# A change to a kernel

A Trainium2 kernel in raw Bass. Each change is traced through the code before it is run; then its result is given, and at the end why.

## The inputs

From the reference program:

~~~python
D_MODEL = 1024
BATCH = 1
SEQ = 256
DEPTH = 1
CTX_LEN = 256
GRID_W = 64
N_HEADS = 8
HEAD_DIM = 64
D_ATTN = N_HEADS * 2 * HEAD_DIM
D_HYENA = D_MODEL
SHORT_CONV = 3
FILTER_EMB = 33
FILTER_ORDER = 64
DECAY_TARGET = 1e-2
FAST_DECAY_PCT = 0.3
SLOW_DECAY_PCT = 1.5
D_FF = 2816
ROPE_THETA = 10000.0
Q_BLOCK = 128
N_MOD = 9
N_PROJ = 3 * D_HYENA + 3 * D_ATTN + 2 * D_MODEL
SPLITS = (3 * D_HYENA, 3 * D_HYENA + D_ATTN, 3 * D_HYENA + 2 * D_ATTN, 3 * D_HYENA + 3 * D_ATTN)
EPS = 1e-6
RWKV_HEAD = 64
RWKV_HEADS = 8
RWKV_DIM = RWKV_HEADS * RWKV_HEAD
W_LORA = 64
A_LORA = 64
G_LORA = 128
DECAY_SCALE = math.exp(-0.5)
LNX_EPS = 64e-5
ATT_HEADS = 8
ATT_KV_HEADS = 2
ATT_HEAD = 64
ATT_DIM = ATT_HEADS * ATT_HEAD
KV_DIM = ATT_KV_HEADS * ATT_HEAD
WINDOW = 128
BLOCK = 128
NEG_INF = -1e30
N_EXPERTS = 16
CAPACITY_FACTOR = 2
EXPERT_FF = 1024
NORM_EPS = 1e-6
RWKV_COLS = 3 * RWKV_DIM + G_LORA + 2 * W_LORA + 2 * A_LORA
_drawn_inputs = setup_inputs
def setup_inputs(seed=0):
    out = dict(first_inputs(seed))
    for name, value in second_inputs(seed + 1).items():
        if name != "x":
            out[name + "_2"] = value
    return out
def setup_inputs(seed=0):
    import zlib
    import numpy as np
    out = dict(_drawn_inputs(seed))
    spreads = {}
    factors = {'norm_g': 3.218,
     'hy_conv_b': 47.46,
     'filt_b1': 5.152,
     'filt_b2': 4.894,
     'filt_b3': 3.166,
     'filt_freq': 8.0,
     'lambda_q1': 5.025,
     'lambda_k1': 7.134,
     'subln_g': 92.349,
     'w_up_f_2': 3.54,
     'w_up_b_2': 3.886,
     'k_k_2': 200.0,
     'ln_x_b_2': 7.825,
     'attn_sink_2': 14.864,
     'a_up_f_2': 2.703,
     'a_up_b_2': 2.935,
     'k_a_2': 3.783,
     'ln_x_w_2': 2.955}
    for name, (base, spread) in spreads.items():
        noise = np.random.default_rng([zlib.crc32(name.encode()), seed]).standard_normal(out[name].shape)
        drawn = base * np.exp(spread * noise) if base else spread * noise
        out[name] = jnp.asarray(drawn.astype(out[name].dtype))
    for name, factor in factors.items():
        out[name] = (out[name] * factor).astype(out[name].dtype)
    return out
~~~

## The kernel

This version passes the check below. Parts that the changes do not touch are left out, as marked.

~~~python
import math
import numpy as np
import concourse.bass as bass
from concourse import mybir
from contextlib import ExitStack
P = 128
D = 1024
T = 256
KD = D // P
D_FF = 2816
FT = D_FF // P
N_MOD = 9
HEADS = 8
# ... lines 14 to 37 left out
H = P // 2
# ... lines 39 to 45 left out
US_K, US_R, US_V, US_G = 2, 6, 10, 14
COLS = [("b_ada", 72), ("g", 48), ("cw0", 24), ("cw1", 24), ("cw2", 24), ("cb", 24), ("hyb", 8), ("subg", 1),
        ("fb", 3), ("ffreq", 1), ("lam", 4), ("nmix", 8), ("mup", 15), ("mun", 15), ("w0", 8), ("a0", 8),
        ("kk", 4), ("ka", 4), ("rk", 4), ("lnw", 4), ("lnb", 4), ("nffn", 8), ("nfin", 8), ("sink", 8)]
# ... lines 50 to 63 left out
def _rot(n, banks=(0, 1, 2, 3)):
    return {b: len(range(i, n, len(banks))) for i, b in enumerate(banks)}
# ... lines 66 to 74 left out
for _s in range(2):
    STAGES += [(f"am{_s}", {2: 6, 6: 6}), (f"inv{_s}", {0: 5, 3: 5, 1: 5, 5: 5}),
               (f"wv{_s}", {0: 1, 3: 1, **({7: 1, 5: 1} if _s else {})}), *(() if _s else (("bq1", {5: 1, 6: 1, 0: 1, 3: 1}),)), (f"far{_s}", {1: 1, 2: 1}),
               (f"tail{_s}", {6: 2 - _s, 3: 1, 0: 1, 5: 1, 1: 1 - _s, 7: 2})]
# ... lines 79 to 88 left out
OUT_SUMS = {r: i for i, r in enumerate((1, 3, 5, 7, 9, 11))}
X_SUMS = {r: i for i, r in enumerate((0, 2, 4, 6, 8, 10, 12, 13, 14))}
BEFORE = {r: (list(fam)[i - 1] if i else None) for fam in (OUT_SUMS, X_SUMS) for r, i in fam.items()}
def pair_count(at, a, b=0):
    i, q_ = at
    return a * q_ + b if i is None else i * (4 * a) + (a * (2 + q_) + b)
def set_count(at, a, b=0):
    i, q_ = at
# ... lines 97 to 103 left out
def nth(at, a=1, b=0):
# ... lines 105 to 109 left out
def gate2_at(t):
    return (f"tail{t // 2}", 7, t % 2) if t < 4 else ("gates2", 2 + t % 2, t // 2 - 2)
AQ_BANKS = (7, 5, 6, 0, 1, 2)
BQ_AT = {(0, 0): ((0, 0), (1, 0)), (0, 1): ((3, 0), (7, 0)), (1, 0): ((5, 0), (6, 0)), (1, 1): ((0, 0), (3, 0))}
FILL_BANKS = (2, 6)
U_BANKS = (6, 3)
WV_BANKS = (((0,), (3,)), ((0, 7), (3, 5)))
# ... lines 117 to 172 left out
        for par in range(2):
# ... lines 174 to 204 left out
def out_slabs(w):
    b = blocks(w)
    out = np.zeros((KD // 2, OUT_STEPS, 16, P, P), b.dtype)
    for p in range(KD // 2):
        for c in range(OUT_STEPS):
            ks = list(out_step(c))
            for n, (o, lo) in enumerate(((0, 0), (0, OUT_HALF), (1, 0), (1, OUT_HALF))):
# ... lines 212 to 221 left out
def lay_out(inp):
# ... lines 223 to 268 left out
    parts = {
# ... lines 270 to 277 left out
        "kk": cols(g["k_k_2"][0]), "ka": cols(g["k_a_2"][0]), "rk": cols(g["r_k_2"][0].reshape(-1)),
# ... lines 279 to 296 left out
def build(nc, dram, out_dram):
# ... lines 298 to 301 left out
    mult, add, sub, mx_op, mn_op = ALU.mult, ALU.add, ALU.subtract, ALU.max, ALU.min
    ds = bass.ds
    ctx = ExitStack()
    with ctx:
# ... lines 306 to 312 left out
        def page(at, words, a=None):
# ... lines 314 to 345 left out
        def c(name, j=0, n=1):
            return col_sb[:, COL0[name] + j:COL0[name] + j + n]
# ... lines 348 to 440 left out
        US = page(8, 15 * 256, 256)
# ... lines 442 to 459 left out
        QQ = page(15, 4096, 128)
        KT = page(17, 2048, 128)
        BT = page(18, 2048, 128)
        AM = page(19, 16 * 384, 384)
        AM_KQ, AM_KR, AM_BR = 0, P, 2 * P
        XT = page(4, 1024, H)
        EB = page(4.5, 1024, H)
        Vtok = page(5, 1024, 512)
# ... lines 468 to 475 left out
        nU = [page(11.75, 512, 64), page(11.25, 512, 64)]
        toks = page(12, 2048, 512)
        rkk = US[:, US_K:US_K + 4, :]
# ... lines 479 to 508 left out
        state_v = sq[:, 0:512].rearrange("p (d j n) -> p d j n", d=2, n=64)
# ... lines 510 to 514 left out
        ps = [ctx.enter_context(nc.psum_tensor(f"bank{i}", [P, 512], fp32)) for i in range(8)]
# ... lines 516 to 605 left out
        rk_step = sem("rk_step")
# ... lines 607 to 642 left out
        def take(pe, stage, b, k):
            v = FILLS[stage][b] + k
            if not (isinstance(v, int) and v == 0):
                pe.wait_ge(evac[b], v)
# ... lines 647 to 692 left out
        def _(sp):
# ... lines 694 to 759 left out
            for j, used in enumerate((3, 4, 5, 7)):
# ... lines 761 to 768 left out
            for n, (lo, hi) in enumerate(((0, 4), (4, 6), (6, 7), (7, 8))):
# ... lines 770 to 772 left out
            for n, q_ in enumerate((1, 2, 0, 3)):
                if q_:
                    sp.wait_ge(out_ready, q_)
                else:
                    sp.wait_ge(out_pool, 1)
                sp.dma_start(out_dram[:, 512 * q_:512 * q_ + 512], page(6 + q_ / 4, 512)).then_inc(out_stored, 16)
            sp.wait_ge(out_stored, 64)
        @block.gpsimd
        def _(pool):
            nc.gpsimd.memset(cond_s[:, :], 0.0).then_inc(zeros_set, 1)
            nc.gpsimd.memset(eps[:, 0:1], EPS).then_inc(zeros_set, 1)
            nc.gpsimd.memset(eps[:, 1:2], LNX_EPS).then_inc(zeros_set, 1)
            nc.gpsimd.memset(fh[:, 0:T], 0.0).then_inc(zeros_set, 1)
            def sum_squares(r, n, terms=KD):
                _, _, at = sums(r)
                acc = sum_slot(r, n)
                for j in range(1, terms):
                    pool.wait_ge(xsum_ready, KD * at + j + 1)
                    if j > 1:
                        pool.wait_ge(xsum_used, 7 * at + j)
                    ins = nc.gpsimd.tensor_tensor(acc, square_slot(r, 0, n) if j == 1 else acc, square_slot(r, j, n), add)
                    if j < KD - 1:
                        ins.then_inc(xsum_used, 2 if j == 1 else 1)
                    else:
                        ins.then_inc(xacc_ready, 1)
            sum_squares(0, 512)
            w = ring[0]
            pool.wait_ge(slab_loaded[0], 16)
            nc.gpsimd.tensor_tensor(in_s1[0], w[:, 8:12, :], w[:, 12:16, :], add).then_inc(ws_ready, 1)
            pool.wait_ge(ws_ready, 1)
            nc.gpsimd.tensor_tensor(in_s2[0], in_s1[0], w[:, 0:4, :], sub).then_inc(ws_ready, 1)
            nc.gpsimd.tensor_tensor(w[:, 8:12, :], w[:, 0:4, :], w[:, 8:12, :], sub).then_inc(ws_ready, 1)
            pool.wait_ge(ws_ready, 2)
            nc.gpsimd.tensor_tensor(in_s4[0], w[:, 4:8, :], in_s2[0], sub).then_inc(ws_ready, 1)
            sum_squares(2, T)
            sum_squares(4, T)
            pool.wait_ge(h_ready, 3 * KD)
            nc.gpsimd.tensor_tensor(kv_t1, kv_t3, h1[:, 0:4, 0:T], sub).then_inc(ht_ready, 1)
            nc.gpsimd.tensor_tensor(kv_t3, h1[:, 4:8, T:2 * T], kv_t3, sub).then_inc(ht_ready, 1)
            pool.wait_ge(ht_ready, 7)
            nc.gpsimd.tensor_tensor(kv_t2, h1[:, 4:8, T:2 * T], kv_t1, sub).then_inc(ht_ready, 1)
            pool.wait_ge(ht_ready, 9)
            nc.gpsimd.tensor_tensor(kv_t4, h1[:, 4:8, 0:T], kv_t2, sub).then_inc(ht_ready, 1)
            for n in range(8):
                slab, s, made = SLAB0["k"] + n, n % 2, 4 * (FT + OUT_SUMMED) + 4 * n
                w0, w1, w2, w3 = kv_blocks(n)
                pool.wait_ge(slab_loaded[slab % RING], 16 * (slab // RING + 1))
                if n > 1:
                    pool.wait_ge(ws_used, FT + OUT_SUMMED + n - 1)
                nc.gpsimd.tensor_tensor(kv_s1[s], w2, w3, add).then_inc(ws_ready, 1)
                pool.wait_ge(ws_ready, made + 1)
                nc.gpsimd.tensor_tensor(kv_s2[s], kv_s1[s], w0, sub).then_inc(ws_ready, 1)
                nc.gpsimd.tensor_tensor(w2, w0, w2, sub).then_inc(ws_ready, 1)
                pool.wait_ge(ws_ready, made + 2)
                nc.gpsimd.tensor_tensor(kv_s4[s], w1, kv_s2[s], sub).then_inc(ws_ready, 1)
            pool.wait_ge(y_ready, 4)
            t1, t2, t3, t4 = (gate_tok[:, 4 * n:4 * n + 4, :] for n in range(4))
            first, second = slice(0, P), slice(P, T)
            nc.gpsimd.tensor_tensor(t1, h1[:, 0:4, second], h1[:, 0:4, first], sub).then_inc(tt_ready, 1)
            nc.gpsimd.tensor_tensor(t3, h1[:, 4:8, second], h1[:, 0:4, second], sub).then_inc(tt_ready, 1)
            pool.wait_ge(tt_ready, 1)
            nc.gpsimd.tensor_tensor(t2, h1[:, 4:8, second], t1, sub).then_inc(tt_ready, 1)
            pool.wait_ge(tt_ready, 3)
            nc.gpsimd.tensor_tensor(t4, h1[:, 4:8, first], t2, sub).then_inc(tt_ready, 1)
            for r in (6, 8, 10, 12):
                sum_squares(r, P)
            kd256 = page(4, 2048, 256)
            pool.wait_ge(mu_ready, 1)
            for n in range(4, 8):
                evacuated(pool, "lora", *lora_at(n))
            for d in range(2):
                for j in range(4):
                    nc.gpsimd.tensor_scalar(kd256[:, 4 * d + j, :], iclr[:, 4 * d + j, :], c("ka", j), tiny[:, 28 + j:29 + j],
                                            mult, add).then_inc(kd_scaled, 1)
            pool.wait_ge(kkr_ready, 1)
            for d in range(2):
                pool.wait_ge(kd_scaled, 4 * d + 4)
                nc.gpsimd.tensor_tensor(kd256[:, 4 * d:4 * d + 4, :], kd256[:, 4 * d:4 * d + 4, :], US[:, US_K:US_K + 4, :], mult)\
                    .then_inc(kd_ready, 1)
            for t in range(US_R, US_R + 4):
                evacuated(pool, "shift", *shift_at(t))
# ... lines 854 to 865 stand in the diff
                                        level[:, N_LEV * d + lv:N_LEV * d + lv + 1, :].to_broadcast([P, 8, H]), mult)\
                    .then_inc(nl_ready, 1)
            pool.wait_ge(keys_ready, 2)
            for s in range(2):
                for d in range(2):
                    if s:
                        got(pool, "inv0", 3 * d, 4)
                    if d == 0:
                        for par in range(2):
                            evacuated(pool, f"bq{s}", *BQ_AT[s, 0][par])
                    else:
                        pool.wait_ge(ad_ready, s + 1)
                    level_part(s, d, 0)
                for lv in range(1, N_LEV):
                    for d in range(2):
                        if lv == 1:
                            pool.wait_ge(x_init, 2 * s + d + 1)
                        else:
                            got(pool, f"inv{s}", 3 * d, lv - 2)
                        level_part(s, d, lv)
# ... lines 886 to 891 stand in the diff
            got(pool, "batt", 7, 0)
            nc.gpsimd.tensor_tensor(gdiag, ident.unsqueeze(1).to_broadcast([P, KD, P]),
                                    c("nffn", 0, 8).unsqueeze(2).to_broadcast([P, KD, P]), mult).then_inc(router_ready, 1)
            sum_squares(13, P, KD - 1)
            sum_squares(14, P, KD - 1)
            evacuated(pool, "moe", 2, 3 * N_GROUPS + 1)
            pool.wait_ge(fin_scaled, 2)
            nc.gpsimd.tensor_tensor(outb[:, 0:2, :], outb[:, 0:2, :], sd[:, 0:T].unsqueeze(1).to_broadcast([P, 2, T]), mult)\
                .then_inc(out_pool, 1)
        @block.tensor
        def _(pe):
            mm = nc.tensor.matmul
            st = Stream(pe, slab_loaded, slab_started, ring, RING)
            def product(out, k_tiles, rhs, last_sem=None, norm=None, arrived=None):
                for k in range(k_tiles):
                    if norm is not None:
                        pe.wait_ge(h_ready, KD * norm + k + 1)
                    if arrived is not None:
                        arrived(k)
                    w, first = st.block()
                    ins = mm(out, lhsT=w, rhs=rhs(k), start=k == 0, stop=k == k_tiles - 1)
                    if first:
                        ins.then_inc(slab_started, 1)
                if last_sem is not None:
                    ins.then_inc(last_sem, 1)
            def stat(r, j, n):
                ready, used, at = sums(r)
                pe.wait_ge(ready, KD * at + j + 1)
                if j == 0:
                    pe.wait_ge(evac[4], norm_fill(r))
                mm(ps[4][:, 0:n], lhsT=ones, rhs=square_slot(r, j, n), start=j == 0, stop=j == 7)\
                    .then_inc(used if j < 7 else full[4], 1)
            def stat_of_sum(r, n):
                pe.wait_ge(oacc_ready if r in OUT_SUMS else xacc_ready, sums(r)[2] + 1)
                if r:
                    pe.wait_ge(evac[4], norm_fill(r))
                mm(ps[4][:, 0:n], lhsT=ones, rhs=sum_slot(r, n), start=True, stop=True).then_inc(full[4], 1)
            def tiles(stage, count, k_tiles, rhs, n=T, norm=None, after=None):
                for t in range(count):
                    b = t % 4
                    take(pe, stage, b, t // 4)
                    product(ps[b][:, 0:n], k_tiles, rhs, full[b], norm if t == 0 else None)
                    if after:
                        after(t)
            def ada_sums(stage, k, kp):
                if kp == 0:
                    take(pe, stage, 7, k)
                pe.wait_ge(head_in[4 * k + kp], 16)
                slab = head_flat[4 * k + kp]
                for q_ in range(4):
                    half, par = q_ // 2, q_ % 2
                    ins = mm(ps[7][32 * q_:32 * q_ + 32, :], lhsT=cond_v[:, 2 * kp + par, :],
                             rhs=slab[:, par * D + half * 512:par * D + half * 512 + 512],
                             start=kp == 0, stop=kp == KD // 2 - 1)
                if kp == KD // 2 - 1:
                    ins.then_inc(full[7], 1)
            def ada_columns(stage, k, k_rows):
                evacuated(pe, stage, 7, k_rows)
                take(pe, stage, 6, k)
                for j in range(4):
                    ins = mm(ps[6][:, 4 * j:4 * j + 4], lhsT=ada_rows[k][:, j * P:j * P + P], rhs=adasel,
                             start=True, stop=True)
                ins.then_inc(full[6], 1)
            def sine_layer(n):
                take(pe, "mlp", 5, n)
                if n == 0:
                    mm(ps[5][0:64, 0:T], lhsT=filt[0:33, 0:64], rhs=zT[0:33, :], start=True, stop=True)\
                        .then_inc(full[5], 1)
                else:
                    pe.wait_ge(sin_ready, n)
                    rows = 64 * n
                    mm(ps[5][0:rows, 0:T], lhsT=filt[:, 64 * n:64 * n + rows], rhs=fh[0:64, 0:T], start=True, stop=True)\
                        .then_inc(full[5], 1)
            def keep_busy(n):
                mm(ps[3][:, 0:n], lhsT=ones, rhs=small[:, 0:n], start=True, stop=True)
            pe.wait_ge(filters_in, 32)
            sine_layer(0)
            pe.wait_ge(consts_in, 16)
            keep_busy(480)
            sine_layer(1)
# ... lines 972 to 1346 left out
            def half_tiles(stage, norm, after):
                held = []
                for half in range(2):
                    for t, b in enumerate(EARLY):
# ... lines 1351 to 1396 left out
            def lora_up(n):
# ... lines 1398 to 1400 left out
                for q_ in range(2):
                    j = 2 * half + q_
                    ins = mm(ps[b][:, q_ * T:q_ * T + T],
                             lhsT=lora[64 * d:64 * d + 64, which * 512 + j * P:which * 512 + j * P + P],
                             rhs=US[64 * d:64 * d + 64, which, :], start=True, stop=True)
# ... lines 1406 to 1431 left out
            for ch in range(2):
                to_tokens(5 + ch, 0, lambda j: US[:, US_V + j, ch * P:ch * P + P])
            def own_products(s):
                for d in range(2):
                    for par in range(2):
                        take(pe, f"bq{s}", *BQ_AT[s, d][par])
                    ch = d if s == 0 else 1 - d
                    for j in range(4):
                        row = 8 * d + 2 * j + ch
                        for par, q_ in ((0, 0), (1, 1), (0, 1), (1, 0)):
                            b, r64, o64 = BQ_AT[s, d][par][0], slice(H * par, H * par + H), slice(H * q_, H * q_ + H)
                            ins = mm(ps[b][o64, H * j:H * j + H], lhsT=BT[r64, row, o64], rhs=QQ[r64, 2 * row, o64],
                                     start=True, stop=True)
                            if d == 0 and j == 3 and q_ != par:
                                ins.then_inc(full[b], 1)
                for j in range(4):
                    for d, par in ((0, 0), (1, 1), (0, 1), (1, 0)):
                        row = 8 * d + 2 * j + (d if s == 0 else 1 - d)
                        b, r64 = BQ_AT[s, 1][par][0], slice(H * par, H * par + H)
                        k64, o64 = (slice(0, H), slice(H, P))[::1 - 2 * d]
                        ins = mm(ps[b][k64, T + H * j:T + H * j + H], lhsT=BT[r64, row, k64], rhs=QQ[r64, 2 * row, o64],
                                 start=True, stop=True)
                        if j == 3 and d != par:
                            ins.then_inc(full[b], 1)
            pe.wait_ge(keys_ready, 1)
            own_products(0)
            bl = [st.block() for _ in range(KD)]
            take(pe, "aq", AQ_BANKS[5], 0)
            for tt in range(2):
                for k in range(KD):
                    ins = mm(ps[AQ_BANKS[5]][:, tt * P:tt * P + P], lhsT=h[:, k, tt * P:tt * P + P], rhs=bl[k][0],
                             start=k == 0, stop=k == KD - 1)
                    if tt == 0 and bl[k][1]:
                        ins.then_inc(slab_started, 1)
            ins.then_inc(full[AQ_BANKS[5]], 1)
            pe.wait_ge(keys_ready, 2)
            keys_to_tokens(0)
            keys_to_tokens(1)
            pe.wait_ge(keys_ready, 3)
            def gate2(t, lo=0, hi=KD):
                stage, b, use = gate2_at(t)
                if lo == 0:
                    take(pe, stage, b, use)
                for k in range(lo, hi):
                    w, first = st.block()
                    ins = mm(ps[b][:, 0:T], lhsT=w, rhs=h[:, k, :], start=k == 0, stop=k == KD - 1)
                    if first:
                        ins.then_inc(slab_started, 1)
                if hi == KD:
                    ins.then_inc(full[b], 1)
            lo64, hi64 = slice(0, H), slice(H, P)
            def pair_products(s, p):
                d = p // 2 if p < 4 else p - 4
                ch = d if s == 0 else 1 - d
                for b in FILL_BANKS:
                    take(pe, f"am{s}", b, p)
                for j in range(2 * (p % 2), 2 * (p % 2) + 2) if p < 4 else range(4):
                    row = 8 * d + 2 * j + ch
                    for par, r64 in enumerate((lo64, hi64)):
                        b = FILL_BANKS[par]
                        if p < 4:
                            o = j % 2 * T
                            ins = mm(ps[b][:, o:o + T], lhsT=KT[r64, row, :], rhs=QQw[r64, row, :], start=True, stop=True)
                            last = j % 2 == 1
                        else:
                            ins = mm(ps[b][:, j * P:j * P + P], lhsT=BT[r64, row, :], rhs=QQ[r64, 2 * row + 1, :], start=True, stop=True)
                            last = j == 3
                        if last:
                            ins.then_inc(full[b], 1)
            def wanted_values(s):
                for b in FILL_BANKS:
                    evacuated(pe, f"am{s}", b, 3)
                if s == 0:
                    for d in range(2):
                        take(pe, "wv0", WV_BANKS[0][d][0], 0)
                    for hd in range(HEADS):
                        for d, near in enumerate((lo64, hi64)):
                            mm(ps[WV_BANKS[0][d][0]][near, 64 * hd:64 * hd + 64], lhsT=AM[near, 8 * d + hd, near],
                               rhs=Vtok[near, d, 64 * hd:64 * hd + 64], start=True, stop=True)
                    for hd in range(HEADS):
                        for d, far in enumerate((hi64, lo64)):
                            b = WV_BANKS[0][d][0]
                            ins = mm(ps[b][far, 64 * hd:64 * hd + 64], lhsT=AM[:, 8 * d + hd, far],
                                     rhs=Vtok[:, d, 64 * hd:64 * hd + 64], start=True, stop=True)
                            if hd == HEADS - 1:
                                ins.then_inc(full[b], 1)
                    return
                evacuated(pe, "tail0", 1, 0)
                evacuated(pe, "tail0", 6, 1)
# ... lines 1521 to 1537 stand in the diff
                    for hd in range(HEADS):
                        for q_ in range(2):
                            r64 = slice(H * q_, H * q_ + H)
                            ins = mm(out[r64, H * hd:H * hd + H], lhsT=lhs[r64, 8 * d + hd, :],
                                     rhs=rhs[r64, 8 * d + hd, :], start=True, stop=True)
                    return ins
                pair_products(s, 0)
                for lv in range(1, N_LEV):
                    for d in range(2):
                        b = 3 * d
                        pe.wait_ge(nl_ready, s * 2 * N_LEV + lv * 2 + d + 1)
                        if lv == 1:
                            pe.wait_ge(x_first, 2 * s + d + 1)
                        else:
                            evacuated(pe, f"inv{s}", (1, 5)[d], lv - 2)
                        take(pe, f"inv{s}", b, lv - 1)
                        diagonal(ps[b], d, NL, Xw).then_inc(full[b], 1)
                    for d in range(2):
                        b, bx = 3 * d, (1, 5)[d]
                        evacuated(pe, f"inv{s}", b, lv - 1)
                        if lv > 1:
                            pe.wait_ge(xt_ready, turned_back(s, lv - 1, d))
                        take(pe, f"inv{s}", bx, lv - 1)
                        diagonal(ps[bx], d, XT, Pw).then_inc(full[bx], 1)
                    pair_products(s, lv)
                wanted_values(s)
                for par in range(2):
                    evacuated(pe, f"bq{s}", *BQ_AT[s, 1][par])
                for d in range(2):
                    evacuated(pe, f"inv{s}", (1, 5)[d], 4)
                take(pe, f"far{s}", 1, 0)
                for hd in range(HEADS):
                    for d in range(2):
                        r64, o64 = (lo64, hi64)[::1 - 2 * d]
                        ins = mm(ps[1][o64, H * hd:H * hd + H], lhsT=FB[s][r64, hd, :],
                                 rhs=Xw[r64, 8 * d + hd, :], start=True, stop=True)
                ins.then_inc(full[1], 1)
                if s == 0:
                    own_products(1)
                else:
                    gate2(2, 0, 4)
                evacuated(pe, f"far{s}", 1, 0)
                for d in range(2):
                    pe.wait_ge(xt_ready, turned_back(s, N_LEV - 1, d))
                take(pe, f"far{s}", 2, 0)
                for hd in range(HEADS):
                    for d in range(2):
                        r64, o64 = (hi64, lo64)[::1 - 2 * d]
                        ins = mm(ps[2][o64, H * hd:H * hd + H], lhsT=PF[r64, hd, :],
                                 rhs=XT[r64, 8 * d + hd, :], start=True, stop=True)
                ins.then_inc(full[2], 1)
                gate2(2 * s, 4 * s, 7)
                for d in range(2):
                    for b in WV_BANKS[s][d]:
                        evacuated(pe, f"wv{s}", b, 0)
                    take(pe, f"tail{s}", U_BANKS[d], 0)
                for hd in range(HEADS):
                    for d, near in enumerate((lo64, hi64)):
                        mm(ps[U_BANKS[d]][near, 64 * hd:64 * hd + 64], lhsT=XT[near, 8 * d + hd, :], rhs=Wsb[d][near, hd, :],
                           start=True, stop=True)
                gate2(2 * s, 7, KD)
                gate2(2 * s + 1, 0, 3)
                evacuated(pe, f"far{s}", 2, 0)
                for hd in range(HEADS):
                    for d, far in enumerate((hi64, lo64)):
                        ins = mm(ps[U_BANKS[d]][far, 64 * hd:64 * hd + 64], lhsT=EB[:, 8 * d + hd, :], rhs=Wsb[d][:, hd, :],
                                 start=True, stop=True)
                        if hd == HEADS - 1:
                            ins.then_inc(full[U_BANKS[d]], 1)
# ... lines 1607 to 1627 stand in the diff
                        take(pe, "tail0", b, d)
                        for j in range(4):
                            heads = [(2 * j + par, ps[b][64 * par:64 * par + 64, 64 * j:64 * j + 64]) for par in range(2)]
                            for hd, o in heads:
                                mm(o, lhsT=toks[:, 2 * d, 64 * hd:64 * hd + 64], rhs=Vtok[:, ch, 64 * hd:64 * hd + 64],
                                   start=True, stop=False)
                            for hd, o in heads:
                                ins = mm(o, lhsT=toks[:, 2 * d + 1, 64 * hd:64 * hd + 64], rhs=nU[d][:, hd, :],
                                         start=False, stop=True)
                        ins.then_inc(full[b], 1)
            def band_scores(n):
                j, par = n // 2, n % 2
                b = n % 2
                take(pe, "batt", b, n // 2)
                for qb in range(2):
                    ins = mm(ps[b][:, qb * T:qb * T + T], lhsT=qa[64 * par:64 * par + 64, j, qb * P:qb * P + P],
                             rhs=ka[64 * par:64 * par + 64, :], start=True, stop=True)
                ins.then_inc(full[b], 1)
            pe.wait_ge(g_ready, 1)
            for i in range(2):
                take(pe, "gn", 2 + i, 0)
                for q_ in range(2):
                    j = 2 * i + q_
                    ins = mm(ps[2 + i][:, q_ * T:q_ * T + T], lhsT=g_up[:, j * P:j * P + P],
                             rhs=US[:, US_G, :], start=True, stop=True)
                ins.then_inc(full[2 + i], 1)
            evacuated(pe, "tail1", 0, 0)
            evacuated(pe, "tail1", 5, 0)
            for i in range(2):
                take(pe, "gn", i, 0)
                mm(ps[i][:, :], lhsT=blk, rhs=page(5.5 + 0.25 * i, 512), start=True, stop=True).then_inc(full[i], 1)
            pe.wait_ge(rk_step, 6)
            for i in range(2):
                take(pe, "gn", 5 + i, 0)
                mm(ps[5 + i][:, :], lhsT=blk, rhs=page(8, 15 * 256)[:, (US_K + 2 * i) * T:(US_K + 2 * i + 2) * T],
                   start=True, stop=True).then_inc(full[5 + i], 1)
            for b in AQ_BANKS:
                evacuated(pe, "aq", b, 0)
            band_scores(0)
            pe.wait_ge(gsq_ready, 1)
            for i in range(2):
                take(pe, "gn", 5 + i, 1)
                mm(ps[5 + i][:, :], lhsT=blk, rhs=gsq[:, i * 512:i * 512 + 512], start=True, stop=True)\
                    .then_inc(full[5 + i], 1)
            for n in range(HEADS):
                j, par = n // 2, n % 2
                if n + 1 < HEADS:
                    band_scores(n + 1)
                gate2(min(2 * n, HEADS - 4 + n) + 4)
                pe.wait_ge(p_ready, HEADS + n + 1)
                b = 5 + n % 2
                take(pe, "batt", b, n // 2)
                for qb in range(2):
                    for kt in range(2):
                        ins = nc.tensor.transpose(ps[b][:, kt * T + qb * P:kt * T + qb * P + P],
                                                  bp[:, 2 * (n % 2) + qb, kt * P:kt * P + P], ident)
                ins.then_inc(full[b], 1)
                if n < HEADS - 4:
                    gate2(2 * n + 5)
                evacuated(pe, "batt", b, n // 2)
                if par == 0:
                    take(pe, "batt", 7, j)
                for kt in range(2):
                    ins = mm(ps[7][64 * par:64 * par + 64, 0:T], lhsT=va[:, kt, 64 * par:64 * par + 64],
                             rhs=bpT[:, 2 * (n % 2) + kt, :], start=kt == 0, stop=kt == 1)
                if par:
                    ins.then_inc(full[7], 1)
            evacuated(pe, "batt", 7, 3)
            tiles("proja", KD, 4, lambda k: oa[:, k, :])
            pe.wait_ge(yr_ready, 1)
            tiles("projr", KD, 4, lambda k: yr[:, k, :])
            def stat_column(r):
                ready, used, at = sums(r)
                pe.wait_ge(used, 7 * at + 7)
                pe.wait_ge(evac[4], norm_fill(r))
                mm(ps[4][:, 0:1], lhsT=sum_slot(r, P), rhs=ones[:, 0:1], start=True, stop=False)
                pe.wait_ge(ready, KD * at + KD)
                mm(ps[4][:, 0:1], lhsT=square_slot(r, KD - 1, P), rhs=ones[:, 0:1], start=False, stop=True)\
                    .then_inc(full[4], 1)
            def route(tt, lo=0, hi=KD):
# ... lines 1708 to 1924 left out
        def _(act):
# ... lines 1926 to 2195 left out
            for t in range(15):
                b, use = shift_at(t)
                got(act, "shift", b, use)
                A(US[:, t, :], ps[b][:, 0:T], ACT.Copy, scale=rt[:, 256 + t:257 + t]).then_inc(us_scaled, 1)
                if t == 6:
                    evacuated(act, "shift", 0, 0)
                    A(US[:, 0, :], US[:, 0, :], ACT.Tanh).then_inc(act_us, 1)
# ... lines 2203 to 2231 left out
            for k in range(3):
# ... lines 2233 to 2237 left out
                for b in (5, 6):
                    got(act, "toks", b, k)
                    dst = Vtok[:, b - 5, :] if k == 0 else toks[:, 2 * (k - 1) + b - 5, :]
                    A(dst, ps[b][:, :], ACT.Copy).then_inc(evac[b], 1)
            evacuated(act, "shift", *shift_at(14))
            A(US[:, US_G, :], US[:, US_G, :], ACT.Sigmoid).then_inc(g_ready, 1)
# ... lines 2244 to 2247 left out
            for s in range(2):
# ... lines 2249 to 2253 left out
                for d in range(2):
                    for par, b in enumerate(WV_BANKS[s][d]):
# ... lines 2256 to 2261 left out
                got(act, f"far{s}", 1, 0)
                A(PF, ps[1][:, :].rearrange("p (i n) -> p i n", n=H), ACT.Copy).then_inc(evac[1], 1)
                for d in range(2):
                    far = (slice(H, P), slice(0, H))[d]
                    act.wait_ge(xt_ready, turned_back(s, N_LEV - 1, d))
                    A(EB[far, 8 * d:8 * d + 8, :], XT[far, 8 * d:8 * d + 8, :], ACT.Copy)
                got(act, f"far{s}", 2, 0)
                for d in range(2):
                    near = (slice(0, H), slice(H, P))[d]
                    ins = A(EB[near, 8 * d:8 * d + 8, :], ps[2][near, :].rearrange("p (i n) -> p i n", n=H), ACT.Copy, scale=-1.0)
# ... lines 2272 to 2275 left out
                got(act, f"tail{s}", U_BANKS[0], 0)
                A(nU[0], ps[U_BANKS[0]][:, :].rearrange("p (h n) -> p h n", n=64), ACT.Copy, scale=-1.0).then_inc(evac[U_BANKS[0]], 1)
# ... lines 2278 to 2385 left out
        def _(dve):
# ... lines 2387 to 2466 left out
            for n in range(3):
                if n == 2:
                    dve.wait_ge(w4_in, 16)
                    for m, op in enumerate((add, sub)):
# ... lines 2471 to 3034 left out
            def shifted(t):
                b, dst = shift_at(t)[0], US[:, t, :]
# ... lines 3037 to 3040 left out
            def kk_scaled():
                for t in range(US_K, US_K + 4):
                    evacuated(dve, "shift", *shift_at(t))
                for j in range(3):
                    do(ts_(kkr[:, j, :], US[:, US_K + j, :], c("kk", j), None, mult))
                ts_(kkr[:, 3, :], US[:, US_K + 3, :], c("kk", 3), None, mult).then_inc(kkr_ready, 1)
# ... lines 3047 to 3053 left out
            def decay_sums(d):
                for n in range(2 * d, 2 * d + 2):
                    evacuated(dve, "lora", *lora_at(n))
                for row in range(8 * d, 8 * d + 8):
                    do(V.tensor_tensor_scan(cum[:, row, :], ones, sig[:, row, :], 0.0, mult, add))
# ... lines 3059 to 3091 left out
            r_rows = page(8, 15 * 256, P)[:, 2 * US_R:2 * US_R + 8, :]
            QQv = QQ.rearrange("p (a w) n -> p a w n", w=2)
# ... lines 3094 to 3099 left out
            for d, o in enumerate(halves):
# ... lines 3101 to 3116 left out
            def first_inverse(s):
                for d in range(2):
                    dve.wait_ge(nl_ready, s * 2 * N_LEV + d + 1)
                    if s:
                        got(dve, "tail0", U_BANKS[d], 0)
# ... lines 3122 to 3126 left out
            def pair_masked(s, p):
# ... lines 3128 to 3130 left out
                for par, b in enumerate(FILL_BANKS):
                    got(dve, f"am{s}", b, p)
                    rows = AM[:, 8 * d:8 * d + 8, :].rearrange("p (j r) n -> p j r n", r=2)
# ... lines 3134 to 3137 left out
                    else:
                        V.copy_predicated(rows[:, :, par, AM_BR:AM_BR + P], keep_bits[:, d, P:2 * P].unsqueeze(1).to_broadcast([P, 4, P]),
                                          ps[b][:, :].rearrange("p (j n) -> p j n", n=P)).then_inc(evac[b], 1)
            dve.wait_ge(masks_in, 48)
            dve.wait_ge(rk_step, 1)
            first_inverse(0)
            for s in range(2):
# ... lines 3145 to 3161 left out
                got(dve, f"tail{s}", U_BANKS[1], 0)
                ts_(nU[1], ps[U_BANKS[1]][:, :].rearrange("p (h n) -> p h n", n=64), -1.0, None, mult).then_inc(evac[U_BANKS[1]], 1)
                if s == 0:
                    first_inverse(1)
                for d in range(2):
                    ch = d if s == 0 else 1 - d
                    w_c = wkv[:, :, ch * P:ch * P + P]
                    y_ps = ps[5 * d][:, :].rearrange("p (j n) -> p j n", n=P)
                    got(dve, f"tail{s}", 5 * d, 0)
                    if s == 0:
                        b = 5 * d + 1
                        V.tensor_copy(w_c, y_ps).then_inc(evac[5 * d], 1)
                        got(dve, "tail0", b, d)
                        tt_(state_v[:, d, :, :], ps[b][:, 0:256].rearrange("p (j n) -> p j n", n=64),
                            scl[:, 4 * d:4 * d + 4].unsqueeze(2).to_broadcast([P, 4, 64]), mult).then_inc(evac[b], 1)
                    else:
                        evacuated(dve, "tail0", 5 - 5 * d, 0)
                        tt_(w_c, w_c, y_ps, add).then_inc(evac[5 * d], 1)
            wkv_flat = page(5.5, 1024)
            evacuated(dve, "tail1", 0, 0)
            evacuated(dve, "tail1", 5, 0)
# ... lines 3183 to 3358 left out
~~~

## The check

Each version is built for the chip and then run in the instruction-level simulator with its race detector on. The run must end, and the outputs must be finite and agree with the reference within bounds. A version can fail by a data race, a semaphore race, a deadlock, NaN or inf, wrong values, a read of memory that it has not written, or a refusal by the build. The simulator fills memory that was never written with NaN and refuses most reads of bytes that still belong to an earlier tile.

## Change 1, to the kernel above

~~~diff
--- before.py
+++ after.py
@@ -854,12 +854,7 @@
             pool.wait_ge(kd_ready, 2)
             nc.gpsimd.tensor_tensor(rkk, kd256[:, 0:4, :], kd256[:, 4:8, :], add).then_inc(rk_step, 1)
             nc.gpsimd.memset(page(19, 2048), 0.0).then_inc(am_zero, 1)
-            pool.wait_ge(rk_step, 1)
-            for j in range(4):
-                nc.gpsimd.tensor_scalar(rkk[:, j, :], rkk[:, j, :], c("rk", j), None, mult).then_inc(rk_step, 1)
             nc.gpsimd.memset(page(20, 2048), 0.0).then_inc(am_zero, 1)
-            pool.wait_ge(rk_step, 5)
-            nc.gpsimd.tensor_tensor(rkk, rkk, US[:, US_R:US_R + 4, :], mult).then_inc(rk_step, 1)
             def level_part(s, d, lv):
                 u8 = slice(8 * d, 8 * d + 8)
                 nc.gpsimd.tensor_tensor(NL[:, u8, :], AD[s][:, u8, :],
@@ -886,6 +881,12 @@
                     if s == 0 and lv == 1:
                         pool.wait_ge(keys_ready, 3)
                         nc.gpsimd.memset(page(21, 2048), 0.0).then_inc(am_zero, 1)
+                if s == 0:
+                    pool.wait_ge(rk_step, 1)
+                    for j in range(4):
+                        nc.gpsimd.tensor_scalar(rkk[:, j, :], rkk[:, j, :], c("rk", j), None, mult).then_inc(rk_step, 1)
+                    pool.wait_ge(rk_step, 5)
+                    nc.gpsimd.tensor_tensor(rkk, rkk, US[:, US_R:US_R + 4, :], mult).then_inc(rk_step, 1)
             pool.wait_ge(router_in, 16)
             nc.gpsimd.tensor_tensor(router_v, router_v, c("nffn", 0, 8).unsqueeze(2).to_broadcast([P, KD, N_EXP]), mult)\
                 .then_inc(router_ready, 1)
@@ -1521,17 +1522,26 @@
                 for d in range(2):
                     for b in WV_BANKS[1][d]:
                         take(pe, "wv1", b, 0)
+                for j in range(4):
+                    for par in range(2):
+                        for d, near in enumerate((lo64, hi64)):
+                            hd = 2 * j + par
+                            mm(ps[WV_BANKS[1][d][par]][near, 64 * j:64 * j + 64], lhsT=AM[near, 8 * d + hd, near],
+                               rhs=Vtok[near, 1 - d, 64 * hd:64 * hd + 64], start=j == 0, stop=False)
+                for j in range(4):
+                    for par in range(2):
+                        for d, far in enumerate((hi64, lo64)):
+                            hd = 2 * j + par
+                            mm(ps[WV_BANKS[1][d][par]][far, 64 * j:64 * j + 64], lhsT=AM[:, 8 * d + hd, far],
+                               rhs=Vtok[:, 1 - d, 64 * hd:64 * hd + 64], start=j == 0, stop=False)
+                for d in range(2):
                     for j in range(4):
-                        for par in range(2):
-                            hd = 2 * j + par
-                            mm(ps[WV_BANKS[1][d][par]][:, 64 * j:64 * j + 64], lhsT=AM[:, 8 * d + hd, AM_KQ:AM_KQ + P],
-                               rhs=Vtok[:, 1 - d, 64 * hd:64 * hd + 64], start=True, stop=False)
                         row = 8 * d + 2 * j + 1 - d
-                        for par, r64 in enumerate((lo64, hi64)):
-                            b = WV_BANKS[1][d][par]
-                            ins = mm(ps[b][:, 64 * j:64 * j + 64], lhsT=QQ[r64, 2 * row, :], rhs=state_v[r64, d, j, :],
-                                     start=False, stop=True)
-                            if j == 3:
+                        for par, q_ in ((0, 0), (1, 1), (0, 1), (1, 0)):
+                            b, r64, o64 = WV_BANKS[1][d][par], (lo64, hi64)[par], (lo64, hi64)[q_]
+                            ins = mm(ps[b][o64, 64 * j:64 * j + 64], lhsT=QQ[r64, 2 * row, o64], rhs=state_v[r64, d, j, :],
+                                     start=False, stop=j == 3)
+                            if j == 3 and q_ != par:
                                 ins.then_inc(full[b], 1)
             for s in range(2):
                 def diagonal(out, d, lhs, rhs):
@@ -1607,21 +1617,25 @@
                 gate2(2 * s + 1, 3)
                 for b in FILL_BANKS:
                     evacuated(pe, f"am{s}", b, 5)
+                if s:
+                    for d in range(2):
+                        take(pe, "tail1", 5 * d, 0)
+                        for j in range(4):
+                            for par, r64 in enumerate((lo64, hi64)):
+                                mm(ps[5 * d][r64, j * P:j * P + P], lhsT=state_v[r64, d, j, :],
+                                   rhs=QQ[r64, 2 * (8 * d + 2 * j + 1 - d) + 1, :], start=j == 0, stop=False)
                 for d in range(2):
                     ch = d if s == 0 else 1 - d
+                    if s == 0:
+                        take(pe, "tail0", 5 * d, 0)
+                    for hd in range(HEADS):
+                        o = ps[5 * d][64 * (hd % 2):64 * (hd % 2) + 64, hd // 2 * P:hd // 2 * P + P]
+                        mm(o, lhsT=Vtok[:, ch, 64 * hd:64 * hd + 64], rhs=AM[:, 8 * d + hd, AM_KR:AM_KR + P],
+                           start=s == 0 and hd < 2, stop=False)
                     evacuated(pe, f"tail{s}", U_BANKS[d], 0)
-                    take(pe, f"tail{s}", 5 * d, 0)
-                    for j in range(4):
-                        row = 8 * d + 2 * j + ch
-                        heads = [(2 * j + par, ps[5 * d][64 * par:64 * par + 64, j * P:j * P + P]) for par in range(2)]
-                        for hd, o in heads:
-                            mm(o, lhsT=Vtok[:, ch, 64 * hd:64 * hd + 64], rhs=AM[:, 8 * d + hd, AM_KR:AM_KR + P],
-                               start=True, stop=False)
-                        for hd, o in heads:
-                            ins = mm(o, lhsT=nU[d][:, hd, :], rhs=AM[:, 8 * d + hd, AM_BR:AM_BR + P], start=False, stop=s == 0)
-                        if s:
-                            for r64, (hd, o) in zip((lo64, hi64), heads):
-                                ins = mm(o, lhsT=state_v[r64, d, j, :], rhs=QQ[r64, 2 * row + 1, :], start=False, stop=True)
+                    for hd in range(HEADS):
+                        o = ps[5 * d][64 * (hd % 2):64 * (hd % 2) + 64, hd // 2 * P:hd // 2 * P + P]
+                        ins = mm(o, lhsT=nU[d][:, hd, :], rhs=AM[:, 8 * d + hd, AM_BR:AM_BR + P], start=False, stop=hd >= HEADS - 2)
                     ins.then_inc(full[5 * d], 1)
                     if s == 0:
                         b = 5 * d + 1
~~~

### Trace

**Step 1. Hunks.**
- Pool, 854: four `rk` scalings and the product with `US_R` leave; `memset(page(20, 2048))` now directly follows the page 19 memset. `rk_step`, `am_zero`, `rkk`.
- Pool, 886: the same five instructions and both waits return at the end of trip `s == 0`.
- PE, 1521: `wv1` (banks 0, 7, 3, 5) is cut into near, far and state products, with `start` only at `j == 0`.
- PE, 1607: `tail` banks 0 and 5; state products move first for `s = 1`, V products move before the U wait, `start` is reduced.

**Step 2. Who counts `rk_step`?** The add gives 1, the four scalings 2 to 5, the last product 6, all from Pool in the same relative order. Printed waits are Pool's 1 and 5, DVE's 1 before `first_inverse(0)`, and PE's 6 before the `gn` products into banks 5 and 6. DVE's 1 still comes from the add, which has not moved. PE's 6 comes later, so the question is a cycle. PE reaches that wait after both trips of `s`. Pool reaches the moved block after `level_part(0, 1, N_LEV - 1)`, whose waits are on `inv0` fills. PE issues those before waiting for 6, and the block itself waits only on Pool's own increments. No cycle forms.

**Step 3. Do the moved reads still find their bytes?** A page is 2048 words (`page(5.5 + 0.25 * i, 512)` steps by 512). `US` covers 8 to 9.875; rows 2 to 5 are `rkk`, rows 6 to 9 are R. The printed buffers `XT` and `EB` (4 to 5), `Vtok` (5 to 5.5), `nU` (11.25 to 12), `toks` (12 to 13), QQ from 15 and AM at 19 to 22 do not reach those rows. The printed ACT writes after the shift go to rows 0 and 14. Lines 468 to 475, which place other buffers, are left out. Pool still passes `evacuated(pool, "shift", ...)` for R before any of this.

**Step 4. Does the page 20 memset lose an order?** The waits it used to follow name `rk_step`, which Pool alone raises, so they ordered no other engine. Pool has already waited `kd_scaled` 8, `kkr_ready` and `kd_ready` 2. The `am_zero` increments remain pages 19, 20, 21 in that order. `level_part(0, 0, 0)` also loses the `rk_step` 5 wait; the four `rk` scalings have moved behind it. Closed on what is printed.

**Step 5. Near and far halves of `wv1`.** Formerly one K=128 product covered all queries. Now for d=0 the near half takes keys 0–63 to queries 0–63, and the far half takes all 128 keys to queries 64–127. For d=1 the halves swap. This drops the far keys for near queries. Are those AM blocks zero? `AM` is zeroed, and `copy_predicated` keeps entries by direction; the `s == 0` branch makes the identical near/far cut with the same d, so the value structure agrees with a forward d=0 and a reverse d=1. `AM_KQ` is 0, so `near` as a column slice selects the right columns. `Vtok[..., 1 - d, 64 * hd ...]` is the old operand.

**Step 6. Written bits in `wv1`.** Bank 0 (d=0, par=0): near j=0 with `start` clears the bits of the bank in quadrants 0 and 1. Near j=1 to 3 write columns 64 to 255 with bits clear, so they overwrite. Far j=0 with `start` touches partitions 64–127, hence quadrants 2 and 3 only; the Trainium skill's PSUM page gives the clear as bank × quadrants written, so the near bits survive. State products then add on all four column blocks. Bank 7 (par=1) sees its own j=0 starts. For d=1, banks 3 and 5 start on partitions 64–127, then 0–63. Every block is written once before it is added to.

**Step 7. Row tiles and increments in `wv1`.** Could two row tiles meet in one bank? Near products into bank 0 always use rows 0–63, into bank 3 rows 64–127, and likewise 7 and 5. Far products use all rows. State products pair par=0 with rows 0–63 and par=1 with rows 64–127, and par chooses the bank, so a bank sees one row tile in that phase. At j=3, order (0,0), (1,1), (0,1), (1,0): the increment falls on (0,1) for bank par 0 and (1,0) for par 1, the last product in each, once per bank as `STAGES` says. Matmuls complete in program order by the TensorE page of the Trainium skill, so that increment covers the rest. `state_v` is still guarded by `evacuated(pe, "tail0", 1, 0)` and `(6, 1)` above.

**Step 8. Operands.** `QQ[r64, 2 * row, o64]` and `state_v[r64, d, j, :]` start on the same partition, K=64, M=64, N=64; the output `o64` starts at 0 or 64. Legal positions. `row` = 8d + 2j + 1 − d, as before.

**Step 9. `tail0`.** d=0, bank 0: hd=0 starts quadrants 0–1, hd=1 starts quadrants 2–3, and hd=2 to 7 land on clear bits at column blocks 1 to 3. After U is evacuated, eight `nU` products add; hd 6 and 7 carry `stop`, and hd=7 increments once. The `take` of bank 0 now precedes the wait for bank 6's evacuation. Could that hang? Both U fills were already incremented with `full[U_BANKS[d]]`, so the evacuators are not short of a PE fill here. Bank 5 for d=1 is taken after bank 0's increment, as before.

**Step 10. `tail1`.** State products run for both d: bank 0 then bank 5, j=0 starting each half, j=1 to 3 overwriting columns 128 to 511. `r64` serves as both row tile and output half, so different row tiles touch different quadrants, the separation the PSUM page requires. V products then have `start=False` (`s == 0` is false) and add; `nU` adds last. The QQ index 2·(8d+2j+1−d)+1 equals the old 2·row+1 with ch=1−d. Taking bank 5 early needs the `wv1` evacuation of bank 5, already awaited by `evacuated(pe, f"wv{s}", b, 0)`. The `am1` use 5 wait still precedes all AM reads here.

**Step 11. Weighing.** No fault followed. The riskiest new access is accumulation over columns whose own first product lacks `start`; it is closed by `start=j == 0` and `start=s == 0 and hd < 2`, each issued first in its bank and quadrants. The remaining doubt is a left-out buffer placement over the R or `rkk` rows. The forecast is that the version passes.

Verdict before the run: it passes the check (chance of passing: 85 in 100).

### Result

The version failed with a data race.

~~~text
PsumBankConflict: PSUM bank conflict (core 0): PE WRITE(bank7) and the earlier PE WRITE(bank7) both use PSUM bank 7, partitions 0-31, and nothing orders them: the earlier instruction is PE instruction #4834 and engine PE is only synchronized with PE instructions through #4811. PSUM collision: two Tensor Engine matmuls from different row tiles (stationary operands at SBUF partitions 0 and 64, tiling mode 64x64) write the same PSUM bank quadrant (partitions 0-63 and 0-63) without ordering. The PE array runs different row tiles of one tiling mode concurrently; on trn2 this is NRT error 1004 (PSUM_COLLISION) at 4 or more fp32 columns per matmul and silently wrong sums at 1-2 columns.
Prior Instruction I-5768 :  PE Matmult out=[dt.float32@bank7_set+192:[[512, 64], [1, 64]]] in=[dt.float32@arena_set+11200:[[47104, 64], [1, 64]], dt.float32@arena_set+41600:[[47104, 64], [1, 64]]] start_tensor_calc=False stop_tensor_calc=False tile_size=(64, 64) tile_position=(0, 0) 
Current Instruction I-5789 :  PE Matmult out=[dt.float32@bank7_set:[[512, 64], [1, 64]]] in=[dt.float32@sq_set+65536:[[1024, 64], [1, 64]], dt.float32@arena_set+3045632:[[47104, 64], [1, 64]]] start_tensor_calc=False stop_tensor_calc=False tile_size=(64, 64) tile_position=(64, 0) 
~~~

## Trying a fix

The earlier write, I-5768, is the near product d=0, par=1, j=3 (bank 7 + 192): `lhsT=AM[near, ...]` takes rows 0-63, tile position (0, 0). The current one, I-5789, is the state product j=0, (par, q_)=(1, 0): rows 64-127, position (64, 0), into the same partitions 0-63. One near and sixteen far products lie between, but no wait, so PE is synchronized only through #4811. Step 7 compared row tiles within each phase, not across phases. The K=64 near cut set it off. Bank 3 (d=1, par=0) has the mirror slip on partitions 64-127; banks 0 and 5 keep one row tile. A repair can order the phases or remove the second row tile. Full keys where d != par need no semaphore; the old K=128 product summed exactly those keys.

~~~diff
--- before.py
+++ after.py
@@ -1527,6 +1527,7 @@
                         for d, near in enumerate((lo64, hi64)):
                             hd = 2 * j + par
-                            mm(ps[WV_BANKS[1][d][par]][near, 64 * j:64 * j + 64], lhsT=AM[near, 8 * d + hd, near],
-                               rhs=Vtok[near, 1 - d, 64 * hd:64 * hd + 64], start=j == 0, stop=False)
+                            keys = near if d == par else slice(0, P)
+                            mm(ps[WV_BANKS[1][d][par]][near, 64 * j:64 * j + 64], lhsT=AM[keys, 8 * d + hd, near],
+                               rhs=Vtok[keys, 1 - d, 64 * hd:64 * hd + 64], start=j == 0, stop=False)
                 for j in range(4):
                     for par in range(2):
~~~

Banks 7 and 3 now receive only full-row products before their state products. The run already let such a pair pass: I-5787 wrote bank 7, partitions 64-127, after full-row far products there. Outputs, `start` flags and increments stay, so no count moves, and the added keys are those of the old product. The `tail1` products keep one 64-row tile per quadrant. What remains is a fault hidden behind this one, likely a left-out buffer over the late `rkk` reads. Chance of passing: 85 in 100.

The patched version passed the check.

The pass confirms that with `keys` full in banks 7 and 3 no reported conflict, wrong value or deadlock remains, the moved `rk` block included; the patched version was not run on a chip. The patch cures the fault without adding a wait. It gives up the 64-row near cut for eight of the sixteen near products. "One near and sixteen far products lie between" leaves out three state products that also lie there.

## Why change 1 failed

The rule that decides the case is in the message and on the PSUM page of the Trainium skill: different row tiles of one tiling mode may not write one bank and quadrant unordered. The near row tile follows d, while the state row tile follows par.

Before the change the value products took all 128 rows, so each `wv1` bank had a single 64-row tile, that of its state products.

The PSUM page calls such a collision real on the chip. Whether these two would overlap there, with sixteen full-row products between them, was not run and is not settled.

The trace in hindsight. Step 7 went wrong. It found that near products into bank 0 "always use rows 0–63, into bank 3 rows 64–127, and likewise 7 and 5", and that state products choose rows by par. It then closed with "a bank sees one row tile in that phase", which is true, but does not answer its own question whether two row tiles meet in one bank across phases. Setting its two findings side by side would have shown the fault. Step 11 took this over: "No fault followed" is false, and it named the accumulation flags as the riskiest access and a left-out buffer as the remaining doubt, while the fault lay in printed lines.

Step 5's comparison with the `s == 0` cut supports the values only. In the printed `s == 0` branch each bank has one d, hence one 64-row tile, and no state product is added afterwards. Step 7's in-order completion served the final increment; it did not answer the row-tile rule.

The patched version lets the near products keep 64 rows only where d equals par, which is where the two rules give the same row tile.

To carry over. When a full-row matmul is cut into 64-row pieces, list for each PSUM bank and quadrant the row tile of every writer across all accumulation phases, since two tiles of one mode there need an ordering even within one group.
